# A change to a kernel

A Trainium2 kernel in raw Bass. Each change is traced through the code before it is run; then its result is given, and at the end why.

## The inputs

From the reference program:

~~~python
D_MODEL = 1024
BATCH = 1
SEQ = 256
DEPTH = 2
N_META = 16
N_MIXERS = 2
D_FF = 2816
CONV_WIDTH = 3
GLA_HEADS = 4
GLA_DK = D_MODEL // 2
GLA_DV = D_MODEL
GLA_HEAD_K = GLA_DK // GLA_HEADS
GLA_HEAD_V = GLA_DV // GLA_HEADS
GLA_GATE_RANK = 16
GLA_GATE_NORMALIZER = 16.0
GLA_CHUNK = 64
DEEPNORM_ALPHA = (2.0 * DEPTH) ** 0.25
DEEPNORM_BETA = (8.0 * DEPTH) ** -0.25
LN_EPS = 1e-5
RMS_EPS = 1e-6
N_CONV_LAYERS = (DEPTH + 1) // 2
N_GLA_LAYERS = DEPTH // 2
kernel_name = "hybrid_shortconv_gla_macaron_deepnorm"
_drawn_inputs = setup_inputs
def setup_inputs(seed: int = 0) -> dict:
    key = jax.random.key(seed)
    ks = jax.random.split(key, 16)
    nrm = jax.random.normal
    D, F = D_MODEL, D_FF
    gla_in_width = 2 * GLA_DK + 2 * GLA_DV + GLA_GATE_RANK
    return {
        "x": nrm(ks[0], (BATCH, SEQ, D), jnp.float32),
        "meta_tokens": nrm(ks[1], (N_META, D), jnp.float32),
        "ln_gain": 1.0 + 0.02 * nrm(ks[2], (DEPTH, 3, D), jnp.float32),
        "ln_bias": 0.02 * nrm(ks[3], (DEPTH, 3, D), jnp.float32),
        "ffn_w_in": nrm(ks[4], (DEPTH, 2, D, 2 * F), jnp.float32) * D ** -0.5,
        "ffn_w_out": nrm(ks[5], (DEPTH, 2, F, D), jnp.float32) * (F ** -0.5 * DEEPNORM_BETA),
        "conv_w_in": nrm(ks[6], (N_CONV_LAYERS, D, 3 * D), jnp.float32) * D ** -0.5,
        "conv_w": nrm(ks[7], (N_CONV_LAYERS, CONV_WIDTH, D), jnp.float32) * CONV_WIDTH ** -0.5,
        "conv_w_out": nrm(ks[8], (N_CONV_LAYERS, D, D), jnp.float32) * (D ** -0.5 * DEEPNORM_BETA),
        "gla_w_in": nrm(ks[9], (N_GLA_LAYERS, D, gla_in_width), jnp.float32) * D ** -0.5,
        "gla_w_gate_up": nrm(ks[10], (N_GLA_LAYERS, GLA_GATE_RANK, GLA_DK), jnp.float32) * GLA_GATE_RANK ** -0.5,
        "gla_b_gate": 0.01 * nrm(ks[11], (N_GLA_LAYERS, GLA_DK), jnp.float32),
        "gla_norm_w": 1.0 + 0.02 * nrm(ks[12], (N_GLA_LAYERS, GLA_HEAD_V), jnp.float32),
        "gla_w_out": nrm(ks[13], (N_GLA_LAYERS, GLA_DV, D), jnp.float32) * (GLA_DV ** -0.5 * DEEPNORM_BETA),
    }
def setup_inputs(seed=0):
    import zlib
    import numpy as np
    out = dict(_drawn_inputs(seed))
    spreads = {}
    factors = {'gla_b_gate': 8.0, 'gla_norm_w': 8.0}
    for name, (base, spread) in spreads.items():
        noise = np.random.default_rng([zlib.crc32(name.encode()), seed]).standard_normal(out[name].shape)
        drawn = base * np.exp(spread * noise) if base else spread * noise
        out[name] = __import__('jax').numpy.asarray(drawn.astype(out[name].dtype))
    for name, factor in factors.items():
        out[name] = (out[name] * factor).astype(out[name].dtype)
    return out
~~~

## The kernel

This version passes the check below. Parts that the changes do not touch are left out, as marked.

~~~python
from contextlib import ExitStack
import concourse.bass as bass
from concourse import mybir
F32 = mybir.dt.float32
F32R = mybir.dt.float32r
ALU = mybir.AluOpType
ACT = mybir.ActivationFunctionType
P = 128
LN_EPS = 1e-5
RMS_EPS = 1e-6
RAW = 4
RING = 8
KU = 8
FOLD = 4
def hybrid_trunk(nc, x, meta_tokens, ln_gain, ln_bias, ffn_w_in, ffn_w_out, conv_w_in, conv_w,
                 conv_w_out, gla_w_in, gla_w_gate_up, gla_b_gate, gla_norm_w, gla_w_out, out):
    _, SEQ, D = x.shape
    META = meta_tokens.shape[0]
    DEPTH = ln_gain.shape[0]
    F = ffn_w_out.shape[2]
    TAPS = conv_w.shape[1]
    RANK, DK = gla_w_gate_up.shape[1:]
    T = META + SEQ
    KD = D // P
    KF = F // P
    HEADS = DK // P
    VT = KD // HEADS
    HV = VT * P
    CH = 64
    NC = SEQ // CH
    BEFORE = NC * CH
    REST = T - BEFORE
    HALF = CH // 2
    LATE = T - P
    ALPHA = (2.0 * DEPTH) ** 0.25
    SETS = 3
    PAIRS = 4
    assert D == KU * P and META < CH // 2 and gla_norm_w.shape[1] == HV and DEPTH == 2
    FFN_IN, FFN_OUT = 2 * KF, 3 * KD
    K_PARTS = [(0, 8), (8, 16), (16, KF)]
    GLA_TILES = 1 + KD // 2 + KD // 2 + KD + KD
    unit0, at = {}, 0
    for name, count in [("f0", FFN_IN + FFN_OUT), ("conv", 4 * KD), ("f1", FFN_IN + FFN_OUT),
                        ("f2", FFN_IN + FFN_OUT), ("gla", GLA_TILES + KD), ("f3", FFN_IN + KF)]:
        unit0[name] = at
        at += count
    UNITS = at
    CONV_PARTS = (1, 2, 0)
    FFN_NORM = [0, 2, 3, 5]
    CONV_NORM, GLA_NORM = 1, 4
    LAST_NORM = 3 * DEPTH - 1
    OUT_UNIT = UNITS - KF
    TAIL = UNITS - RING
    TB = SEQ // P
    LAST_PARTS = [(0, 0, D // 2, 4), (0, D // 2, D, 5), (1, 0, D // 2, 6), (1, D // 2, 3 * D // 4, 7), (1, 3 * D // 4, D, 0)]
    LAST_OF = [[i for i, part in enumerate(LAST_PARTS) if part[0] == b] for b in range(TB)]
    LINE = 64
    CLOSE_AT = LINE // 4
    ctx = ExitStack()
    with ctx:
        def sb(name, shape, dt=F32):
            return ctx.enter_context(nc.sbuf_tensor(name, shape, dt))
        def sem(name):
            return ctx.enter_context(nc.semaphore(name))
# ... lines 65 to 71 stand in the diff
        def close_packed(area):
            words = area[:].rearrange("p k t -> p (k t)")
            return words[:, CLOSE_AT:CLOSE_AT + KD * SEQ].rearrange("p (k t) -> p k t", k=KD)
        x_close = close_packed(x_hi_area), close_packed(x_lo_area)
        def x_of(n_tok):
            return (x_hi, x_lo, tokens(n_tok)) if n_tok == T else (*x_close, slice(0, SEQ))
        resid = sb("resid", [P, KD, T])
        consts = sb("consts", [P, 6 * KD * 2 + TAPS * KD + VT])
        ident = sb("ident", [P, P])
        z0_hi = sb("z0_hi", [P, T], F32R)
        minus128 = sb("minus128", [P, P], F32R)
        meanD = sb("meanD", [P, P])
        meanV = sb("meanV", [P, P])
        eps = sb("eps", [P, 3])
        table_warm = sb("table_warm", [P, 1])
        shift = sb("shift", [P, T])
        total = sb("total", [P, T])
        total_sq = sb("total_sq", [P, T])
        sq = sb("sq", [P, 2, T])
        mean = sb("mean", [P, T])
        mean_sq = sb("mean_sq", [P, T])
        var = std = mean_sq
        rstd = sb("rstd", [P, T])
        scaled = sb("scaled", [P, 3, T])
        silu_g = sb("silu_g", [P, SETS, T])
# ... lines 97 to 103 stand in the diff
        with ExitStack() as first:
            x_tok = first.enter_context(nc.sbuf_tensor("x_tok", [P, SEQ // P, D], F32))
            meta_tok = first.enter_context(nc.sbuf_tensor("meta_tok", [META, D], F32))
            const_rows = first.enter_context(nc.sbuf_tensor("const_rows", [P, P], F32))
            count = first.enter_context(nc.sbuf_tensor("count", [P, 512], mybir.dt.int32))
            idle = first.enter_context(nc.sbuf_tensor("idle", [P, 512], mybir.dt.bfloat16))
        with ExitStack() as conv:
            cu = conv.enter_context(nc.sbuf_tensor("cu", [P, 2, TAPS - 1 + T], F32))
            u_sb = conv.enter_context(nc.sbuf_tensor("u_sb", [P, 2, T], F32))
            conv_t = conv.enter_context(nc.sbuf_tensor("conv_t", [P, 2, T], F32))
            yc_hi = conv.enter_context(nc.sbuf_tensor("yc_hi", [P, KD, T], F32R))
            yc_lo = conv.enter_context(nc.sbuf_tensor("yc_lo", [P, KD, T], F32R))
        gla = ctx.enter_context(ExitStack())
        def gb(name, shape, dt=F32):
            return gla.enter_context(nc.sbuf_tensor(name, shape, dt))
        pad_y = gb("pad_y", [P, 5 * LINE // 8])
        y_hi = gb("y_hi", [P, KD, SEQ], F32R)
        y_lo = gb("y_lo", [P, KD, SEQ], F32R)
        kT = gb("kT", [P, HEADS, T])
        qT = gb("qT", [P, HEADS, SEQ])
        q_pos = gb("q_pos", [P, HEADS, SEQ])
        k_tiles = gb("k_tiles", [P, 2, NC // 2, 5, CH])
        q_late = sq[:, :, 0:LATE]
        gate_area = gb("gate_area", [P, 2, KD * SEQ])
        log_a = gate_area[:, 0, 0:HEADS * T].rearrange("p (h t) -> p h t", h=HEADS)
        soft = gate_area[:, 1, 0:HEADS * T].rearrange("p (h t) -> p h t", h=HEADS)
        o_sb = gate_area[:, 0, 0:KD * SEQ].rearrange("p (m t) -> p m t", m=KD)
        silu_out = gate_area[:, 1, 0:KD * SEQ].rearrange("p (m t) -> p m t", m=KD)
        b_sb = soft
        restart = shift
        d_ref = scaled
        d_last = gb("d_last", [P, 2, BEFORE])
        e_buf = silu_g
        e_last = gb("e_last", [P, BEFORE])
# ... lines 138 to 145 stand in the diff
            bias_row = last_stage.enter_context(nc.sbuf_tensor("bias_row", [P, D], F32))
            moments = last_stage.enter_context(nc.sbuf_tensor("moments", [P, TB, 3, 6], F32))
            mean_var = last_stage.enter_context(nc.sbuf_tensor("mean_var", [P, TB, 2], F32))
            tok_std = last_stage.enter_context(nc.sbuf_tensor("tok_std", [P, TB], F32))
            tok_rstd = last_stage.enter_context(nc.sbuf_tensor("tok_rstd", [P, TB], F32))
        v_tok = gb("v_tok", [P, 2, 3, HV])
        sT = gb("sT", [P, 2, 2, T])
        o_sq = gb("o_sq", [P, VT, SEQ])
        o_sum = gb("o_sum", [P, SEQ])
        rms = gb("rms", [P, HEADS, SEQ])
        y_t = q_pos
        gzT = sb("gzT", [P, T])
        gate_up = sb("gate_up", [P, DK])
        bank = [ctx.enter_context(nc.psum_tensor(f"bank{i}", [P, 512], F32)) for i in range(8)]
        raw_landed = [sem(f"raw_landed{i}") for i in range(RAW)]
        hi_split, lo_split, unit_used = sem("hi_split"), sem("lo_split"), sem("unit_used")
        rows_landed, gate_landed = sem("rows_landed"), sem("gate_landed")
        meta_landed, x_landed = sem("meta_landed"), [sem("x_landed0"), sem("x_landed1")]
        ident_zeroed, masks_set, fills_done = sem("ident_zeroed"), sem("masks_set"), sem("fills_done")
        consts_turned, consts_ready = sem("consts_turned"), sem("consts_ready")
        x_turned, first_resid = sem("x_turned"), sem("first_resid")
        idle_set, counted = sem("idle_set"), sem("counted")
# ... lines 168 to 173 stand in the diff
        shifted, sq_ready, total_ready, totals_ready = sem("shifted"), sem("sq_ready"), sem("total_ready"), sem("totals_ready")
        stat_ready, mean_copied, meansq_ready = sem("stat_ready"), sem("mean_copied"), sem("meansq_ready")
        z_summed, sq_summed = sem("z_summed"), sem("sq_summed")
        mean_filled, z0_rounded = sem("mean_filled"), sem("z0_rounded")
        centred, var_ready, std_ready, rstd_ready = sem("centred"), sem("var_ready"), sem("std_ready"), sem("rstd_ready")
        scaled_ready, h_ready = sem("scaled_ready"), sem("h_ready")
        pad_zeroed, u_copied, conv_step, yc_ready = sem("pad_zeroed"), sem("u_copied"), sem("conv_step"), sem("yc_ready")
        gz_ones, gla_evac = sem("gz_ones"), sem("gla_evac")
        logits_made, logits_folded, soft_step, log_a_ready = sem("logits_made"), sem("logits_folded"), sem("soft_step"), sem("log_a_ready")
        alpha_applied, shift_off = sem("alpha_applied"), sem("shift_off")
        restart_set, scanned, diffs_ready = sem("restart_set"), sem("scanned"), sem("diffs_ready")
        exps_ready, kst_ready, decayed = sem("exps_ready"), sem("kst_ready"), sem("decayed")
        gate_zeroed = sem("gate_zeroed")
        late_step, late_ready, margin_set = sem("late_step"), sem("late_ready"), sem("margin_set")
        v_turned, v_tok_ready = sem("v_turned"), sem("v_tok_ready")
        scores_made, scores_copied, scores_masked = sem("scores_made"), sem("scores_copied"), sem("scores_masked")
        o_made, o_copied, o_squared, o_summed = sem("o_made"), sem("o_copied"), sem("o_squared"), sem("o_summed")
        ms_made, rms_root, rms_ready = sem("ms_made"), sem("rms_root"), sem("rms_ready")
        o_scaled = sem("o_scaled")
        y_step, last_step, yhi_ready, y_ready = sem("y_step"), sem("last_step"), sem("yhi_ready"), sem("y_ready")
        row_landed = sem("row_landed")
        last_made, moments_ready, moments_joined = sem("last_made"), sem("moments_ready"), sem("moments_joined")
        tok_std_ready, tok_rstd_ready, gained = sem("tok_std_ready"), sem("tok_rstd_ready"), sem("gained")
        out_ready, out_stored = sem("out_ready"), sem("out_stored")
        POOL_LOWS = 5
        Y_CHUNKS = {19: (0, 1), 20: (2,), 21: (3,), 22: (4,), 23: (5,), 24: (6, 7)}
        SPLITS = {9: (14,), 10: (15,), 11: (16,), 12: (17,), 13: (18, 19), 14: (20,), 15: (21, 22), 16: (23,), 17: (24, 25)}
        SPLITS.update({j: (j + RING,) for j in range(18, GLA_TILES - 1)})
        def ln_gain_col(q, k):
            return consts[:, q * KD + k:q * KD + k + 1]
        def ln_bias_col(q, k):
            return consts[:, (6 + q) * KD + k:(6 + q) * KD + k + 1]
        def gain_at(q, k):
            return consts[:, bass.ds(k + q * KD, 1)]
        def conv_col(tap, m):
            return consts[:, bass.ds((12 + tap) * KD + m, 1)]
        def norm_col(vt):
            return consts[:, (12 + TAPS) * KD + vt:(12 + TAPS) * KD + vt + 1]
        def tokens(n):
            return slice(T - n, T)
        def tile_bank(j):
            return 4 + (j - 3) % 3
        block = ctx.enter_context(nc.Block())
        @block.sync
        def _(sp):
            def load(n, source):
                if n >= RAW:
                    sp.wait_ge(lo_split, n + 1 - RAW)
                cols = source.shape[-1]
                dst = raw[:, n % RAW, :].rearrange("p (k c) -> p k c", c=P)[:, 0:source.shape[1], 0:cols]
                sp.dma_start(dst, source).then_inc(raw_landed[n % RAW], 16)
            def columns(w):
                return w.rearrange("(k p) n -> p k n", p=P)
            def load_ffn(f, n0):
# ... lines 228 to 239 left out
            for half in range(2):
                part = slice(half * D // 2, (half + 1) * D // 2)
# ... lines 242 to 263 left out
            for part in range(2 * TB):
                sp.wait_ge(out_ready, part + 1)
                b, cols = part // 2, slice(part % 2 * D // 2, (part % 2 + 1) * D // 2)
# ... lines 267 to 269 left out
        def _(pool):
# ... lines 271 to 276 left out
            for source in (ln_gain.rearrange("l s (k p) -> (l s k) p", p=P),
# ... lines 278 to 280 left out
                pool.dma_start(const_rows[row:row + source.shape[0], :], source).then_inc(rows_landed, 16)
                row += source.shape[0]
# ... lines 283 to 288 left out
            def add_up(q, n_tok):
                cols = tokens(n_tok)
                def chunk(mo):
# ... lines 292 to 295 left out
                    nc.gpsimd.tensor_tensor(total[:, cols], before, resid[:, slice(mo, mo + 1), cols],
                                            ALU.add).then_inc(total_ready, 1)
# ... lines 298 to 300 left out
                    nc.gpsimd.tensor_tensor(total_sq[:, cols], total_sq[:, cols], sq[:, mo % 2, cols],
                                            ALU.add).then_inc(totals_ready, 1)
                for mo in range(1, KD - 1):
                    chunk(mo)
            def centre(q, n_tok):
                cols = tokens(n_tok)
                pool.wait_ge(mean_copied, q + 1)
                for k in range(KD):
                    pool.wait_ge(zglo_ready, KD * q + k + 1)
                    nc.gpsimd.tensor_tensor(resid[:, k, cols], resid[:, k, cols], mean[:, cols],
# ... lines 311 to 335 left out
            def sum_squares(h):
# ... lines 337 to 339 left out
                nc.gpsimd.tensor_tensor(o_sum[:], o_sq[:, 0, :], o_sq[:, 1, :], ALU.add).then_inc(o_summed, 1)
# ... lines 341 to 376 left out
            pool.wait_ge(unit_used, unit0["f3"] + FOLD)
# ... lines 378 to 380 left out
        def _(act):
# ... lines 382 to 386 left out
            def square_chunk(q, mo, n_tok):
# ... lines 388 to 397 left out
                nc.scalar.activation(sq[:, mo % 2, cols], resid[:, slice(mo, mo + 1), cols],
                                     ACT.Square).then_inc(sq_ready, 1)
            def round_raw(q, mo, n_tok):
                cols = tokens(n_tok)
                at = slice(mo, mo + 1)
                nc.scalar.activation(zg_hi[:, at, cols], resid[:, at, cols], ACT.Identity,
# ... lines 404 to 411 left out
            def normalise(q, n_tok, late=None, early=None):
# ... lines 413 to 416 left out
                nc.scalar.activation(mean[:, cols], bank[4][:, 0:n_tok], ACT.Copy).then_inc(mean_copied, 1)
# ... lines 418 to 460 left out
            def ffn(f, n0, n_tok, q, early=None):
                cols = tokens(n_tok)
                def silu(t):
                    g = KF * f + t
                    if q is not None and 2 * t < FOLD:
                        act.wait_ge(fold_ready, FOLD * q + 2 * t + 1)
                        nc.scalar.activation(silu_g[:, t % SETS, cols], unfolded[:, 2 * t, cols], ACT.Silu,
                                             bias=fold_bias[:, 2 * t:2 * t + 1]).then_inc(silu_ready, 1)
# ... lines 469 to 536 left out
            def copy_u(m):
                if m == 0:
                    act.wait_ge(fold_ready, FOLD * FFN_NORM[0] + 2)
                    nc.scalar.activation(u_sb[:, 0, :], unfolded[:, 1, :], ACT.Identity,
                                         bias=fold_bias[:, 1:2]).then_inc(u_copied, 1)
# ... lines 542 to 556 left out
            def gate_logit_inputs():
                act.wait_ge(gz_ones, 1)
                act.wait_ge(fold_ready, FOLD * FFN_NORM[2] + 1)
                nc.scalar.activation(gzT[0:RANK, :], unfolded[0:RANK, 0, :], ACT.Identity,
                                     bias=fold_bias[0:RANK, 0:1]).then_inc(gla_evac, 1)
            ffn(2, unit0["f2"], T, FFN_NORM[1], gate_logit_inputs)
            n0 = unit0["gla"]
            def unfolded_k(j):
                act.wait_ge(fold_ready, FOLD * FFN_NORM[2] + j + 1)
                nc.scalar.activation(kT[:, j - 1, :], unfolded[:, j, :], ACT.Identity,
                                     bias=fold_bias[:, j:j + 1]).then_inc(gla_evac, 1)
            def gla_tile(j):
                act.wait_ge(unit_used, n0 + j + 1)
                ps = bank[tile_bank(j)]
                if j <= HEADS:
                    nc.scalar.activation(kT[:, j - 1, :], ps[:, 0:T], ACT.Copy).then_inc(gla_evac, 1)
                elif j <= 2 * HEADS:
                    nc.scalar.mul(qT[:, j - 1 - HEADS, :], ps[:, 0:SEQ], float(P) ** -0.5).then_inc(gla_evac, 1)
                elif j <= 2 * HEADS + KD:
# ... lines 576 to 578 left out
                    nc.scalar.activation(vT[:, v % 2, :], ps[:, 0:T], ACT.Copy).then_inc(gla_evac, 1)
                else:
# ... lines 581 to 583 left out
                    nc.scalar.activation(silu_out[:, m, :], ps[:, 0:SEQ], ACT.Silu).then_inc(gla_evac, 1)
# ... lines 585 to 606 left out
            def copy_v(v):
# ... lines 608 to 611 left out
                half = slice(vt * P, (vt + 1) * P)
# ... lines 613 to 636 left out
            for j in range(1, FOLD):
# ... lines 638 to 686 left out
            out_projection(GLA_NORM, n0 + GLA_TILES, 1, SEQ)
            ffn(3, unit0["f3"], SEQ, GLA_NORM)
        @block.vector
        def _(dve):
            def split_lo(n):
                dve.wait_ge(hi_split, n + 1)
                s = n % RING
                nc.vector.tensor_tensor(w_lo[:, s, :], raw[:, n % RAW, :], w_hi[:, s, :].bitcast(F32),
                                        ALU.subtract).then_inc(lo_split, 1)
            def take_shift(q, mo, n_tok):
                r = resid[:, slice(mo, mo + 1), tokens(n_tok)]
                nc.vector.tensor_tensor(r, r, shift[:, tokens(n_tok)], ALU.add).then_inc(shift_off, 1)
            def z_chunk(q, mo, n_tok):
                cols = tokens(n_tok)
                scale = 0.5 if q in FFN_NORM else 1.0
                z = resid[:, slice(mo, mo + 1), cols]
                if mo == 0:
                    if q == 0:
                        dve.wait_ge(first_resid, 2)
                        dve.wait_ge(alpha_applied, KD - 2)
                    else:
                        dve.wait_ge(resid_ready, KD * q)
                if mo == 1:
                    dve.wait_ge(shift_meaned, q + 1)
                    nc.vector.tensor_copy(shift[:, cols], bank[4][:, 0:n_tok]).then_inc(shift_copied, 1)
                    dve.wait_ge(shift_copied, q + 1)
                    nc.vector.tensor_tensor(resid[:, 0:1, cols], resid[:, 0:1, cols], shift[:, cols],
                                            ALU.add).then_inc(shifted, 1)
                    if q in FFN_NORM:
                        take_shift(q, 1, n_tok)
                if mo >= 1 and q in FFN_NORM:
                    dve.wait_ge(shift_off, (KD - 1) * FFN_NORM.index(q) + mo)
                nc.vector.scalar_tensor_tensor(out=z, in0=bank[6 + mo % 2][:, 0:n_tok], scalar=scale, in1=z,
                                               op0=ALU.mult, op1=ALU.add).then_inc(z_ready, 1)
                if 1 <= mo < KD - 1 and q in FFN_NORM:
                    take_shift(q, mo + 1, n_tok)
            def add_total(q, mo, n_tok):
                cols = tokens(n_tok)
                dve.wait_ge(z_ready, KD * q + mo + 1)
                if mo >= 2:
                    dve.wait_ge(total_ready, (KD - 2) * q + mo - 1)
                before = resid[:, 0, cols] if mo == 1 else total[:, cols]
                nc.vector.tensor_tensor(total[:, cols], before, resid[:, mo, cols], ALU.add).then_inc(total_ready, 1)
            def add_square(q, mo, n_tok):
                cols = tokens(n_tok)
                dve.wait_ge(sq_ready, KD * q + mo + 1)
                if mo >= 2:
                    dve.wait_ge(totals_ready, (KD - 2) * q + mo - 1)
                nc.vector.tensor_tensor(total_sq[:, cols], total_sq[:, cols], sq[:, mo % 2, cols],
                                        ALU.add).then_inc(totals_ready, 1)
            def raw_columns(q):
                for what, col in ((0, T), (1, T + 1)):
                    source = consts[:, (6 * what + q) * KD:(6 * what + q + 1) * KD].rearrange("p (k o) -> p k o", o=1)
                    nc.vector.tensor_copy(zg_hi[:, :, col:col + 1], source).then_inc(fold_cols, 1)
# ... lines 741 to 747 stand in the diff
                at = slice(mo, mo + 1)
                dve.wait_ge(zghi_ready, KD * q + mo + 1)
                nc.vector.scalar_tensor_tensor(out=zg_lo[:, at, cols], in0=resid[:, at, cols],
                                               scalar=gain_at(q, mo), in1=zg_hi[:, at, cols].bitcast(F32),
                                               op0=ALU.mult, op1=ALU.subtract).then_inc(zglo_ready, 1)
            def unfold(q, n0, u, n_tok):
# ... lines 754 to 763 stand in the diff
            def normalise(q, n_tok, late=None, early=None):
                cols = tokens(n_tok)
                out_hi, out_lo, out_cols = x_of(n_tok)
                dve.wait_ge(z_ready, KD * (q + 1))
                dve.wait_ge(total_ready, (KD - 2) * (q + 1))
                nc.vector.tensor_tensor(total[:, cols], total[:, cols], resid[:, KD - 1, cols], ALU.add).then_inc(z_summed, 1)
                raw_low(q, KD - 2, n_tok)
                if q not in FFN_NORM:
                    add_square(q, KD - 2, n_tok)
                dve.wait_ge(sq_ready, KD * (q + 1))
                dve.wait_ge(totals_ready, (KD - 2) * (q + 1))
                nc.vector.tensor_tensor(total_sq[:, cols], total_sq[:, cols], sq[:, (KD - 1) % 2, cols],
                                        ALU.add).then_inc(sq_summed, 1)
                raw_low(q, KD - 1, n_tok)
                def x_low(k):
                    dve.wait_ge(xhi_ready, KD * (q + 1) + k + 1)
                    nc.vector.scalar_tensor_tensor(out=out_lo[:, k, out_cols], in0=resid[:, k, cols], scalar=ln_bias_col(q, k),
                                                   in1=out_hi[:, k, out_cols].bitcast(F32), op0=ALU.add,
                                                   op1=ALU.subtract).then_inc(xlo_ready, 1)
                dve.wait_ge(stat_ready, 2 * q + 2)
                dve.wait_ge(meansq_ready, q + 1)
                nc.vector.tensor_tensor(var[:, cols], bank[5][:, 0:n_tok], mean_sq[:, cols], ALU.subtract).then_inc(var_ready, 1)
                dve.wait_ge(std_ready, q + 1)
                nc.vector.reciprocal(rstd[:, cols], std[:, cols]).then_inc(rstd_ready, 1)
                dve.wait_ge(rstd_ready, q + 1)
                for k in range(KD):
                    dve.wait_ge(centred, KD * q + k + 1)
                    into = resid[:, k, cols]
                    nc.vector.scalar_tensor_tensor(out=into, in0=resid[:, k, cols],
                                                   scalar=ln_gain_col(q, k), in1=rstd[:, cols], op0=ALU.mult,
                                                   op1=ALU.mult).then_inc(scaled_ready, 1)
                    if k >= 1:
                        x_low(k - 1)
                    if k == 1 and early is not None:
                        early()
                x_low(KD - 1)
                if early is None:
                    split_lo(late + RING)
            def out_projection(q, n0, parts, n_tok, early=None):
                def chunk(mo):
                    n = n0 + parts * mo
                    if mo == KD - 1:
                        for u in range(parts - 1):
                            if n + u + RING < UNITS:
                                split_lo(n + u + RING)
                        dve.wait_ge(unit_used, n + parts)
                        z_chunk(q, mo, n_tok)
                        normalise(q, n_tok, n + parts - 1, early)
                        return
                    for u in range(parts - 1):
                        if n + u + RING < UNITS:
                            split_lo(n + u + RING)
                    dve.wait_ge(unit_used, n + parts)
# ... lines 817 to 829 left out
            def ffn(f, n0, n_tok, q, early=None):
                cols = tokens(n_tok)
                def gate_times_up(t):
# ... lines 833 to 835 left out
                    if q is not None and 2 * t < FOLD:
                        dve.wait_ge(fold_ready, FOLD * q + 2 * t + 2)
                        nc.vector.scalar_tensor_tensor(out=prod[:, s, cols], in0=unfolded[:, 2 * t + 1, cols],
                                                       scalar=fold_bias[:, 2 * t + 1:2 * t + 2], in1=silu_g[:, s, cols],
                                                       op0=ALU.add, op1=ALU.mult).then_inc(prod_ready, 1)
# ... lines 841 to 845 left out
                    at_t = slice(t, t + 1)
# ... lines 847 to 878 left out
            def last_projection():
# ... lines 880 to 882 left out
                for b in range(TB):
# ... lines 884 to 892 left out
                    for half in range(2):
# ... lines 894 to 903 left out
                        cols = slice(half * D // 2, (half + 1) * D // 2)
                        nc.vector.scalar_tensor_tensor(out=z_tok[:, b, cols], in0=z_tok[:, b, cols], scalar=tok_rstd[:, b:b + 1],
                                                       in1=bias_row[:, cols], op0=ALU.mult, op1=ALU.add).then_inc(out_ready, 1)
# ... lines 907 to 932 left out
            def convolve(m):
# ... lines 934 to 937 left out
                mm = m
                at_m = slice(mm, mm + 1)
                t0, t1 = conv_t[:, 0:1, :], conv_t[:, 1:2, :]
                if m == 0:
                    nc.vector.scalar_tensor_tensor(out=cu[:, s, TAPS - 1:TAPS - 1 + T], in0=unfolded[:, 0, :],
                                                   scalar=fold_bias[:, 0:1], in1=u_sb[:, s, :], op0=ALU.add,
                                                   op1=ALU.mult).then_inc(conv_step, 1)
                elif m == 1:
                    nc.vector.scalar_tensor_tensor(out=cu[:, s, TAPS - 1:TAPS - 1 + T], in0=unfolded[:, 3, :],
                                                   scalar=fold_bias[:, 3:4], in1=u_sb[:, s, :], op0=ALU.add,
# ... lines 948 to 952 left out
                nc.vector.tensor_scalar(t0, cu[:, s:s + 1, 0:T], conv_col(0, mm), None, ALU.mult).then_inc(conv_step, 1)
                dve.wait_ge(conv_step, done + 2)
                nc.vector.scalar_tensor_tensor(out=t1, in0=cu[:, s:s + 1, 1:1 + T], scalar=conv_col(1, mm), in1=t0,
                                               op0=ALU.mult, op1=ALU.add).then_inc(conv_step, 1)
                dve.wait_ge(conv_step, done + 3)
                nc.vector.scalar_tensor_tensor(out=t0, in0=cu[:, s:s + 1, 2:2 + T], scalar=conv_col(2, mm), in1=t1,
                                               op0=ALU.mult, op1=ALU.add).then_inc(conv_step, 1)
                split_lo(n0 + 3 * m + 1 + RING)
                dve.wait_ge(conv_step, done + 4)
                if m == 0:
                    nc.vector.scalar_tensor_tensor(out=conv_t[:, 1, :], in0=unfolded[:, 2, :], scalar=fold_bias[:, 2:3],
                                                   in1=conv_t[:, 0, :], op0=ALU.add, op1=ALU.mult).then_inc(conv_step, 1)
# ... lines 965 to 972 left out
            def conv_chunk(m):
                n = n0 + 3 * m
                split_lo(n + RING)
                if m == 0:
                    for u in range(1, FOLD):
# ... lines 978 to 993 left out
            def run_sums(h):
# ... lines 995 to 997 left out
                nc.vector.tensor_tensor_scan(out=b_sb[:, h, :], data0=restart[:], data1=log_a[:, h, :], initial=0.0,
                                             op0=ALU.mult, op1=ALU.add).then_inc(scanned, 1)
# ... lines 1000 to 1012 left out
            def late_decays(h):
                def pairs(first):
                    return decay[:, h, first:2 * NC:4].rearrange("p (a o) -> p a o", o=1).broadcast_to([P, NC // 2, CH])
# ... lines 1016 to 1060 left out
            for u in range(1, FOLD):
# ... lines 1062 to 1067 left out
            dve.wait_ge(unit_used, n0 + FOLD)
# ... lines 1069 to 1102 left out
                if j == 19:
                    for h in range(2, HEADS):
                        invert_rms(h)
                        scale_o(h)
            y_low(KD - 3)
            gate_output(KD - 1)
            y_low(KD - 2)
            y_low(KD - 1)
            for u in range(GLA_TILES - 3, GLA_TILES):
                split_lo(n0 + u + RING)
            out_projection(GLA_NORM, n0 + GLA_TILES, 1, SEQ)
            ffn(3, unit0["f3"], SEQ, GLA_NORM)
        @block.tensor
        def _(pe):
            def block_of(w, n, k):
                return w[:, n % RING, k * P:(k + 1) * P]
            def by_rows(ap):
                return ap.rearrange("p (i j e) -> p j i e", e=4, j=4)
            def multiply(ps, n, source, cols, k0=0, k1=KU, first=True, last=True, ready=None, before_last=None, middles=()):
                hi, lo = source
                walk = by_rows if ps.shape[-1] == T else lambda ap: ap
                into = walk(ps)
                if ready is None and before_last is None and not middles:
                    pe.wait_ge(hi_split, n + 1)
                    for k in range(k0, k1):
                        nc.tensor.matmul(into, block_of(w_hi, n, k - k0), walk(hi[:, k, cols]), start=first and k == k0, stop=False)
                    pe.wait_ge(lo_split, n + 1)
                    for k in range(k0, k1):
                        nc.tensor.matmul(into, block_of(w_lo, n, k - k0), walk(hi[:, k, cols]), start=False, stop=False)
                    for k in range(k0, k1):
                        mm = nc.tensor.matmul(into, block_of(w_hi, n, k - k0), walk(lo[:, k, cols]), start=False,
                                              stop=last and k == k1 - 1)
                    mm.then_inc(unit_used, 1)
                    return
                pe.wait_ge(lo_split, n + 1)
                for k in range(k0, k1):
                    if ready is not None:
                        pe.wait_ge(ready[0], ready[1] + k + 1)
                    if before_last is not None and k == k1 - 1:
                        before_last()
                    for at, extra in middles:
                        if k == at:
                            extra()
                    w_h, w_l = block_of(w_hi, n, k - k0), block_of(w_lo, n, k - k0)
                    nc.tensor.matmul(into, w_h, walk(hi[:, k, cols]), start=first and k == k0, stop=False)
                    nc.tensor.matmul(into, w_h, walk(lo[:, k, cols]), start=False, stop=False)
                    mm = nc.tensor.matmul(into, w_l, walk(hi[:, k, cols]), start=False, stop=last and k == k1 - 1)
                mm.then_inc(unit_used, 1)
            def mean_total(q, n_tok):
                pe.wait_ge(z_summed, q + 1)
                nc.tensor.matmul(bank[4][:, 0:n_tok], meanD[:], total[:, tokens(n_tok)], start=True,
                                 stop=True).then_inc(stat_ready, 1)
            def mean_squares(q, n_tok):
                pe.wait_ge(sq_summed, q + 1)
# ... lines 1157 to 1171 stand in the diff
                pe.wait_ge(fold_cols, 4 * (q + 1))
                part(0, 0, 5)
                mean_total(q, n_tok)
                mean_squares(q, n_tok)
                part(0, 5, KD - 1)
                pe.wait_ge(lo_split, n0 + 2)
                part(1, 0, KD - 1)
                part(0, KD - 1, KD)
                part(1, KD - 1, KD)
                for u in range(2, FOLD):
                    pe.wait_ge(lo_split, n0 + u + 1)
                    part(u, 0, KD)
                pe.wait_ge(mean_copied, q + 1)
                pe.wait_ge(var_ready, q + 1)
            def out_projection(q, n0, k_parts, source, ready, n_tok):
                shift_in = 0 if source[0].shape[2] == T else T - n_tok
                src_cols = slice(tokens(n_tok).start - shift_in, T - shift_in)
                cols = tokens(n_tok)
                parts = len(k_parts)
                def mean_of_first():
                    pe.wait_ge(z0_rounded, q + 1)
                    nc.tensor.matmul(bank[4][:, 0:n_tok], minus128[:], z0_hi[:, cols], start=True,
                                     stop=True).then_inc(shift_meaned, 1)
                def chunk(mo):
                    ps = bank[6 + mo % 2][:, 0:n_tok]
                    def shift_sum():
                        if mo == 1:
                            mean_of_first()
                        nc.tensor.matmul(ps, minus128[:], z0_hi[:, cols], start=False, stop=False)
                    if mo >= 2:
                        pe.wait_ge(z_ready, KD * q + mo - 1)
                    for u, (k0, k1) in enumerate(k_parts):
                        if mo == 1 and parts == 3 and u == 1:
                            mean_of_first()
                        multiply(ps, n0 + parts * mo + u, source, src_cols, k0, k1, u == 0, u == parts - 1,
                                 ready if mo == 0 else None, shift_sum if mo >= 1 and parts == 1 else None)
                for mo in range(KD):
                    chunk(mo)
            def ffn(f, n0, n_tok, q):
                in_hi, in_lo, cols = x_of(n_tok)
                def tile(t, ready=None):
                    g = KF * f + t
                    if t >= PAIRS:
                        pe.wait_ge(mid_ready, g - PAIRS + 1)
                    for half in range(2):
                        multiply(bank[2 * (t % PAIRS) + half][:, 0:n_tok], n0 + 2 * t + half, (in_hi, in_lo), cols,
                                 ready=ready if half == 0 else None)
                if q is None:
                    first_multiply(n0)
                    pe.wait_ge(first_resid, 2)
                    multiply(bank[1][:, 0:T], n0 + 1, (x_hi, x_lo), cols)
                    turn_constants()
                    pe.wait_ge(alpha_applied, 2)
# ... lines 1225 to 1238 left out
            def first_multiply(n):
                pe.wait_ge(hi_split, n + 1)
                pe.wait_ge(first_resid, 1)
                ps = bank[0][:, 0:T]
                for k in range(KD):
                    pe.wait_ge(xlo_ready, k + 1)
                    nc.tensor.matmul(ps, block_of(w_hi, n, k), x_hi[:, k, :], start=k == 0, stop=False)
                    nc.tensor.matmul(ps, block_of(w_hi, n, k), x_lo[:, k, :], start=False, stop=False)
                pe.wait_ge(lo_split, n + 1)
                for k in range(KD):
                    mm = nc.tensor.matmul(ps, block_of(w_lo, n, k), x_hi[:, k, :], start=False, stop=k == KD - 1)
                mm.then_inc(unit_used, 1)
# ... lines 1251 to 1253 left out
            def last_projection():
# ... lines 1255 to 1258 left out
                def accumulate(k, i, last):
                    b, c0, c1, at = LAST_PARTS[i]
                    toks, cols = slice(META + b * P, META + (b + 1) * P), slice(c0, c1)
                    ps, slot = by_rows(bank[at][:, 0:c1 - c0]), (OUT_UNIT + k) % RING
                    nc.tensor.matmul(ps, mid_hi[:, k, toks], by_rows(w_hi[:, slot, cols]), start=False, stop=False)
                    nc.tensor.matmul(ps, mid_hi[:, k, toks], by_rows(w_lo[:, slot, cols]), start=False, stop=False)
                    return nc.tensor.matmul(ps, mid_lo[:, k, toks], by_rows(w_hi[:, slot, cols]), start=False, stop=last)
# ... lines 1266 to 1269 left out
                for k in range(KF - RING):
                    pe.wait_ge(lo_split, OUT_UNIT + k + 1)
                    pe.wait_ge(mid_ready, 3 * KF + k + 1)
                    for i in range(len(LAST_PARTS)):
                        mm = accumulate(k, i, False)
                    mm.then_inc(unit_used, 1)
                for k in range(KF - RING, KF):
                    pe.wait_ge(lo_split, OUT_UNIT + k + 1)
                    pe.wait_ge(mid_ready, 3 * KF + k + 1)
                    for i in LAST_OF[0]:
                        mm = accumulate(k, i, k == KF - 1)
                mm.then_inc(last_made, len(LAST_OF[0]))
                for i in LAST_OF[1]:
                    for k in range(KF - RING, KF):
                        mm = accumulate(k, i, k == KF - 1)
                    mm.then_inc(last_made, 1)
# ... lines 1286 to 1296 left out
            for k in range(KD):
# ... lines 1298 to 1301 left out
                chunk_cols = slice(k * P, (k + 1) * P)
                nc.tensor.transpose(bank[k][:, 0:META], meta_tok[:, chunk_cols], ident[0:META, 0:META])
                for b in range(SEQ // P):
                    mm = nc.tensor.transpose(bank[k][:, META + b * P:META + (b + 1) * P], x_tok[:, b, chunk_cols], ident[:])
                mm.then_inc(x_turned, 1)
            ffn(0, unit0["f0"], T, None)
            n0 = unit0["conv"]
            every = slice(0, T)
# ... lines 1310 to 1330 left out
            def turn_v(v):
# ... lines 1332 to 1335 left out
                for b in range(BEFORE // P):
                    mm = nc.tensor.transpose(bank[7][:, b * P:(b + 1) * P], vT[:, v % 2, b * P:(b + 1) * P], ident[:])
                mm.then_inc(v_turned, 1)
            def scores(h):
# ... lines 1340 to 1344 left out
                ps = bank[0]
                tiles = k_tiles[:, h % 2, :, :, :].rearrange("p a b i -> p a (b i)")
                def product(keys, first, queries):
                    rows, count = keys.shape[-1], queries.shape[-1]
                    return nc.tensor.matmul(ps[0:rows, first:first + count], keys, queries, start=True, stop=True)
# ... lines 1350 to 1356 left out
            def outputs(h):
# ... lines 1358 to 1361 left out
                for vt in range(VT):
                    v_cols, end = slice(vt * P, (vt + 1) * P), (vt + 1) * SEQ
# ... lines 1364 to 1367 left out
                    mm = nc.tensor.matmul(bank[3][:, end - REST:end], v_tok[:, h % 2, 2, v_cols],
                                          sT[:, h % 2, 1, P + REST:P + 2 * REST], start=False, stop=True)
                mm.then_inc(o_made, 1)
# ... lines 1371 to 1419 left out
~~~

## The check

Each version is built for the chip and then run in the instruction-level simulator with its race detector on. The run must end, and the outputs must be finite and agree with the reference within bounds. A version can fail by a data race, a semaphore race, a deadlock, NaN or inf, wrong values, a read of memory that it has not written, or a refusal by the build. The simulator fills memory that was never written with NaN and refuses most reads of bytes that still belong to an earlier tile.

## Change 1, to the kernel above

~~~diff
--- before.py
+++ after.py
@@ -65,7 +65,9 @@
         raw = sb("raw_weights", [P, RAW, KU * P])
         w_hi = sb("weights_hi", [P, RING, KU * P], F32R)
         w_lo = sb("weights_lo", [P, RING, KU * P], F32R)
-        pad_x = sb("pad_x", [P, LINE // 2])
+        edge = sb("edge", [P, LINE // 2])
+        fold_pair = edge[:, 0:2 * FOLD].rearrange("p (u w) -> p u w", w=2)
+        fold_bias = fold_pair[:, :, 1]
         x_hi_area = sb("x_hi", [P, KD, T + 48], F32R)
         x_lo_area = sb("x_lo", [P, KD, T + 48], F32R)
         x_hi, x_lo = x_hi_area[:, :, 0:T], x_lo_area[:, :, 0:T]
@@ -97,7 +99,7 @@
         prod = sb("prod", [P, SETS, T])
         alpha_bias = sb("alpha_bias", [P, 6 * KD])
         unfolded = sb("unfolded", [P, FOLD, T])
-        fold_bias = sb("fold_bias", [P, FOLD])
+        pad_f = sb("pad_f", [P, FOLD])
         with ExitStack() as inner:
             mid_hi = inner.enter_context(nc.sbuf_tensor("mid_hi", [P, KF, T], F32R))
             mid_lo = inner.enter_context(nc.sbuf_tensor("mid_lo", [P, KF, T], F32R))
@@ -138,8 +140,8 @@
         decay = gb("decay", [P, HEADS, 2 * NC])
         vT = prod[:, 0:2, :]
         with ExitStack() as raw_stage:
-            zg_hi = raw_stage.enter_context(nc.sbuf_tensor("zg_hi", [P, KD, T + 2], F32R))
-            zg_lo = raw_stage.enter_context(nc.sbuf_tensor("zg_lo", [P, KD, T + 2], F32R))
+            zg_hi = raw_stage.enter_context(nc.sbuf_tensor("zg_hi", [P, KD, T + 8], F32R))
+            zg_lo = raw_stage.enter_context(nc.sbuf_tensor("zg_lo", [P, KD, T], F32R))
         with ExitStack() as last_stage:
             z_tok = last_stage.enter_context(nc.sbuf_tensor("z_tok", [P, TB, D], F32))
             gain_row = last_stage.enter_context(nc.sbuf_tensor("gain_row", [P, D], F32))
@@ -168,6 +170,7 @@
         xhi_ready, xlo_ready, resid_ready = sem("xhi_ready"), sem("xlo_ready"), sem("resid_ready")
         zghi_ready, zglo_ready, fold_cols = sem("zghi_ready"), sem("zglo_ready"), sem("fold_cols")
         fold_step, fold_ready, alpha_bias_ready = sem("fold_step"), sem("fold_ready"), sem("alpha_bias_ready")
+        fold_summed = sem("fold_summed")
         silu_ready, prod_ready = sem("silu_ready"), sem("prod_ready")
         midhi_ready, mid_ready = sem("midhi_ready"), sem("mid_ready")
         z_ready, shift_meaned, shift_copied = sem("z_ready"), sem("shift_meaned"), sem("shift_copied")
@@ -741,7 +744,7 @@
                 for what, col in ((0, T), (1, T + 1)):
                     source = consts[:, (6 * what + q) * KD:(6 * what + q + 1) * KD].rearrange("p (k o) -> p k o", o=1)
                     dve.wait_ge(fold_cols, 4 * q + 1 + what)
-                    nc.vector.tensor_tensor(zg_lo[:, :, col:col + 1], source, zg_hi[:, :, col:col + 1].bitcast(F32),
+                    nc.vector.tensor_tensor(zg_hi[:, :, col + 2:col + 3], source, zg_hi[:, :, col:col + 1].bitcast(F32),
                                             ALU.subtract).then_inc(fold_cols, 1)
             def raw_low(q, mo, n_tok):
                 cols = tokens(n_tok)
@@ -754,10 +757,14 @@
                 cols = tokens(n_tok)
                 ps = bank[u]
                 dve.wait_ge(unit_used, n0 + u + 1)
-                nc.vector.scalar_tensor_tensor(out=unfolded[:, u, cols], in0=mean[:, cols], scalar=ps[:, n_tok:n_tok + 1],
+                nc.vector.tensor_scalar(fold_pair[:, u, 0:1], ps[:, n_tok:n_tok + 1], ps[:, n_tok + 2:n_tok + 3], None,
+                                        ALU.add).then_inc(fold_summed, 1)
+                nc.vector.tensor_scalar(fold_pair[:, u, 1:2], ps[:, n_tok + 1:n_tok + 2], ps[:, n_tok + 3:n_tok + 4], None,
+                                        ALU.add)
+                dve.wait_ge(fold_summed, FOLD * q + u + 1)
+                nc.vector.scalar_tensor_tensor(out=unfolded[:, u, cols], in0=mean[:, cols], scalar=fold_pair[:, u, 0:1],
                                                in1=ps[:, 0:n_tok], op0=ALU.mult, op1=ALU.subtract,
                                                reverse1=True).then_inc(fold_step, 1)
-                nc.vector.tensor_copy(fold_bias[:, u:u + 1], ps[:, n_tok + 1:n_tok + 2])
                 dve.wait_ge(fold_step, FOLD * q + u + 1)
                 nc.vector.tensor_tensor(unfolded[:, u, cols], unfolded[:, u, cols], rstd[:, cols],
                                         ALU.mult).then_inc(fold_ready, 1)
@@ -1157,15 +1164,15 @@
                 nc.tensor.matmul(bank[5][:, 0:n_tok], meanD[:], total_sq[:, tokens(n_tok)], start=True,
                                  stop=True).then_inc(stat_ready, 1)
             def multiply_raw(n0, q, n_tok):
-                cols = slice(T - n_tok, T + 2)
+                first, walk = T - n_tok, by_rows if n_tok == T else lambda ap: ap
                 def part(u, k0, k1):
-                    ps = bank[u][:, 0:n_tok + 2]
+                    ps = bank[u][:, 0:n_tok + 4]
                     for k in range(k0, k1):
                         pe.wait_ge(zglo_ready, KD * q + k + 1)
                         w_h, w_l = block_of(w_hi, n0 + u, k), block_of(w_lo, n0 + u, k)
-                        nc.tensor.matmul(ps, w_h, zg_hi[:, k, cols], start=k == 0, stop=False)
-                        nc.tensor.matmul(ps, w_h, zg_lo[:, k, cols], start=False, stop=False)
-                        mm = nc.tensor.matmul(ps, w_l, zg_hi[:, k, cols], start=False, stop=k == KD - 1)
+                        nc.tensor.matmul(ps, w_h, zg_hi[:, k, first:T + 4], start=k == 0, stop=False)
+                        nc.tensor.matmul(walk(ps[:, 0:n_tok]), w_h, walk(zg_lo[:, k, first:T]), start=False, stop=False)
+                        mm = nc.tensor.matmul(ps[:, 0:n_tok + 2], w_l, zg_hi[:, k, first:T + 2], start=False, stop=k == KD - 1)
                     if k1 == KD:
                         mm.then_inc(unit_used, 1)
                 pe.wait_ge(lo_split, n0 + 1)
~~~

### Trace

1. The diff, in order.
 - `pad_x` becomes `edge` [P,32]; `fold_pair` is its first 8 floats as [P,4,2], and `fold_bias` is column 1 of each pair.
 - The old `fold_bias` tensor [P,4] becomes `pad_f` of the same size.
 - `zg_hi` rows go from 274 to 280 columns, `zg_lo` rows from 274 to 272.
 - New semaphore `fold_summed`.
 - `raw_columns` writes the low gain and bias to `zg_hi` columns T+2 and T+3, no longer to `zg_lo`.
 - `unfold` gains two [P,1] sums from PSUM and a wait, and loses the `tensor_copy`.
 - `multiply_raw` uses widths n+4, n and n+2 in banks 0 to 3.

2. Layout before the raw stage. `pad_x` and `edge` are both 128 B, and `fold_bias` and `pad_f` both 16 B. Every address after them up to `decay` is therefore unchanged. `edge` holds 32 floats and 2*FOLD = 8 are used. `pad_x` was padding with no printed reader, and `x_close` starts inside `x_hi_area`, so nothing shares these bytes.

3. Does the resized `zg` pair collide with something new? Before, it took 2*8*274*4 = 17536 B. Now it takes 8960 + 8704 = 17664 B. The stage is freed, and the following tensors overlay it: `v_tok` 6144, `sT` 4352, `o_sq` 2048, `o_sum` 1024, `rms` 4096, which total 17664. These tensors keep their sizes, so `gzT` does not move; the pair ends exactly where `rms` ends, so `gzT` is not touched. The 128 newly covered bytes are `rms[:, 3, 224:256]`. `last_stage` is about 16.6 KB and stays inside.

4. Is the use of those 128 bytes ordered? `zg_lo` chunk 7 is written by `raw_low(q, KD-1)` on Vector. Around the GLA stage, q=3 comes before it and q=4 after. The q=3 reads end with units n0..n0+3, and Vector has `dve.wait_ge(unit_used, n0 + FOLD)` before its GLA work. `rms` for head 3 comes far down that chain, after scores and outputs. For q=4, `scale_o(h)` for heads 2 and 3 stands at j == 19 in Vector's own stream, ahead of `out_projection(GLA_NORM, ...)`. Its body is left out. The old layout already put `zg_lo` over the first 3968 bytes of `rms`, head 3 included, and the same instructions touch the rest of that head.

5. The boundary between the two tensors also shifts: `zg_hi` now reaches offset 8960 instead of 8768, inside `sT` (6144 to 10496). Scalar's `round_raw(4, 7)` writes there. `sT[:,1]` starts at 8320, so Scalar already wrote into the same slot before. The last reader of `sT` is the Tensor engine in `outputs(3)`, whose results feed y and then z of q=4, on which `resid` and the rounding depend. At 53792 B from the start of the gla region, `zg` also lies beyond `mid_hi`/`mid_lo` (47872 B) and the conv tensors (about 24 KB), so there is no overlap with those.

6. `raw_columns(q)`: the copies write columns T and T+1 and raise `fold_cols` to 4q+2. The subtractions wait for 4q+1 and 4q+2, read column `col`, and write `col+2`. Column T+2 is the low gain and T+3 the low bias; neither destination overlaps a source. The output is F32R as before. Each adds one, reaching 4q+4, and the Tensor engine has `pe.wait_ge(fold_cols, 4 * (q + 1))` before `part(0, 0, 5)`. Columns T+4 to T+7 are never written; the widest read is `first:T + 4`, which stops at T+3. The write-after-read guard from the previous q is the one on column T of the same tensor, read by the same matmul instruction.

7. Matmul arithmetic. For n=272, first=0: the first matmul has 276 columns, the third 274, and the second 272 through `by_rows`, since 272 = 17*4*4. For n=256, first=16: moving slices 16:276, 16:272 and 16:274 give 260, 256 and 258 columns, matching their PSUM widths. All fit one bank of 512.
 - Data columns get wh*zh + wh*zl + wl*zh.
 - Column n gets (wh+wl)*g_hi, and column n+2 gets wh*g_lo.
 - Column n+1 gets (wh+wl)*b_hi, and column n+3 gets wh*b_lo.
 The sums n + (n+2) and n+1 + (n+3) equal the former contents.

8. Do the written-bits hold? k=0 has `start=True` over all n+4 columns, which clears the bank and overwrites. Later matmuls have `start=False` and land on set bits, including columns n+2 and n+3 for k=1..7. The permuted walk is applied to output and input alike, so each element meets its own address. Splitting part 0 at k=5 around `mean_total` uses banks 4 and 5 only.

9. Columns n+2 and n+3 never see `stop=True`, because the closing matmul is n+2 wide. Could that spoil the read? The Trainium skill's PSUM page says `last_mm` behaves as flag 0 and has no observable effect, and that a synchronised read of a partial sum is allowed. The closing matmul still carries `unit_used`, and matmuls complete in program order, so these columns are final by then. Whether the simulator demands a stop per column is not shown; this remains a small doubt.

10. Are the new `tensor_scalar` operands legal? in0 is PSUM [P,1] and the scalar is PSUM [P,1]. The same page limits Vector to one PSUM tensor input and says that pointer scalars do not count. The output is fp32 in SBUF. All operands start at partition 0. The form with `None` and `ALU.add` matches `convolve`'s `tensor_scalar`.

11. Same-engine hazards in `unfold`. Sum 0 increments `fold_summed`; the wait FOLD*q+u+1 precedes the `scalar_tensor_tensor` that reads `fold_pair[:, u, 0:1]`. The count runs 1..4 for q=0 and 17..20 for q=4, in step with `fold_step`, which has the same formula and one increment per call. There is a single producer and waiter, both on Vector.

12. Sum 1 has no increment. Who reads `fold_bias`? Scalar and Vector read it after `fold_ready`, incremented by the final `tensor_tensor`. Vector's queue is strict FIFO, and between sum 1 and that increment stand another Vector instruction and a `fold_step` wait that this later instruction satisfies. Its completion follows sum 1's. The removed copy also carried no increment and stood nearer, so the new place gives more distance. Its PSUM read is likewise finished before `fold_ready`, on which later users of banks 0 to 3 depend.

13. `fold_bias[:, 2*t:2*t+1]`, `fold_bias[0:RANK, 0:1]` and `fold_bias[:, 3:4]` still yield one-column operands, now with step 2 in a dimension of size 1. Start addresses are multiples of 4 B. Overwriting for the next q happens under `unit_used` of the next group, as the old copy did; the guard chain through `mid_ready` or later steps is unchanged.

14. Weighing. No printed line yields a fault. The riskiest new access is Vector's read of PSUM columns n+2 and n+3, closed by `dve.wait_ge(unit_used, n0 + u + 1)` on the later, in-order matmul; next is the `zg_lo` growth over `rms`, kept off `gzT` by exact equality at 17664 B. The version is expected to pass, with residual risk in the missing stop flag and in omitted lines.

Verdict before the run: it passes the check (chance of passing: 87 in 100).

### Result

The version passed the check.

## Why change 1 passed

A near version was refused by the build:

~~~text
AssertionError: ran out of SBUF while allocating tensor gate_up (dt.float32[128, 512]); need 2048B, have 2016B (base=227328, top=229344)
  line 1424, in kernel: hybrid_trunk(nc, *args)
  line 161, in hybrid_trunk: gate_up = sb("gate_up", [P, DK])
  line 62, in sb: return ctx.enter_context(nc.sbuf_tensor(name, shape, dt))
~~~

From that version to this one:

~~~diff
--- before.py
+++ after.py
@@ -141,5 +141,5 @@
         vT = prod[:, 0:2, :]
         with ExitStack() as raw_stage:
-            zg_hi = raw_stage.enter_context(nc.sbuf_tensor("zg_hi", [P, KD, T + 16], F32R))
+            zg_hi = raw_stage.enter_context(nc.sbuf_tensor("zg_hi", [P, KD, T + 8], F32R))
             zg_lo = raw_stage.enter_context(nc.sbuf_tensor("zg_lo", [P, KD, T], F32R))
         with ExitStack() as last_stage:
@@ -156,5 +156,4 @@
         o_sum = gb("o_sum", [P, SEQ])
         rms = gb("rms", [P, HEADS, SEQ])
-        pad_s = gb("pad_s", [P, LINE])
         y_t = q_pos
         gzT = sb("gzT", [P, T])
~~~

The tight place is SBUF space. `zg_hi` with `T + 8` takes 8*280*4 = 8960 B and `zg_lo` with `T` takes 8704 B, 17664 B in all. The tensors laid over them after the stage closes, `v_tok`, `sT`, `o_sq`, `o_sum` and `rms`, also total 17664 B, so the stage does not reach past them; they are unchanged, so nothing after them moves.

The near version had `T + 16` (9216 B, stage 17920 B) and `pad_s` of 256 B, which brought the overlaying tensors to 17920 B as well. `gzT` and `gate_up` therefore sat 256 B higher. The message gives base 227328 and top 229344: 2016 B left against 2048 B needed, 32 B short. Without the pad, the base becomes 227072 and `gate_up` ends at 229120, leaving 224 B. The deciding rule, that allocations must end by the top, comes from the message.

In the arithmetic, `zg_hi[:, :, col + 2:col + 3]` feeds only the `w_h` matmul, and the two `tensor_scalar` sums restore the old gain and bias columns. `dve.wait_ge(unit_used, n0 + u + 1)` orders the PSUM reads after the last matmul. `dve.wait_ge(fold_summed, FOLD * q + u + 1)` orders the scalar read after its write. The near run tests only the space, not these waits; removing one is not run.

On a chip. No chip run of this version is shown, and a pass in the simulator leaves that open.

The trace in hindsight. The forecast was right. Step 3 decided the space question: the overlaying tensors are unchanged, so `gzT` does not move, and 8960 + 8704 = 17664 B, equal to them, does not reach it. It stopped short of the near limit, which only the message shows. Steps 6 to 8 and 11 close the arithmetic and the new read.

The pass settles step 9's doubt for the simulator in this kernel: columns n+2 and n+3 may be read there after the closing matmul, which has `stop=True` in the same bank.

Step 4 rested on the left-out body of `scale_o(h)`, step 5 on left-out waits that must stand ahead of the rounding in `round_raw` (its printed start has none), and step 13 on a guard chain that is only partly printed.

To carry over. When a padded tensor in a freed stage is widened, compare the stage's bytes with those of the tensors laid over it, and check that any pad added to match still leaves room for the last allocation.
